# A change to a kernel

A Trainium2 kernel in Tile for eight cores. Each change is traced through the code before it is run; then its result is given, and at the end why.

## The inputs

From the reference program:

~~~python
D_MODEL = 1024
BATCH = 1
SEQ = 4096
DEPTH = 2
N_HEADS = 16
N_KV_HEADS = 4
HEAD_DIM = 64
GROUP = N_HEADS // N_KV_HEADS
ATTN_WIDTH = N_HEADS * HEAD_DIM
KV_WIDTH = N_KV_HEADS * HEAD_DIM
WINDOW = 128
BLOCK = 128
ATTN_IN = 2 * ATTN_WIDTH + 2 * KV_WIDTH
POOL_WIDTH = D_MODEL
POOL_WINDOWS = (2, 4, 8, 16)
N_POOL_GROUPS = len(POOL_WINDOWS)
POOL_GC = POOL_WIDTH // N_POOL_GROUPS
POOL_IN = 2 * POOL_WIDTH
N_MIXERS = 2
N_A = (DEPTH + 1) // 2
N_B = DEPTH // 2
EPS = 1e-6
kernel_name = "hybrid_swa_sink_multiscale_pool"
_drawn_inputs = setup_float32
def setup_float32(seed: int = 0) -> dict:
    key = jax.random.key(0)
    ks = jax.random.split(key, 12)
    out_scale = 1.0 / math.sqrt(2.0 * DEPTH)
    x = jax.random.normal(ks[0], (BATCH, SEQ, D_MODEL), jnp.float32)
    norm_g = 1.0 + 0.05 * jax.random.normal(ks[1], (DEPTH, D_MODEL), jnp.float32)
    attn_w_in = jax.random.normal(ks[2], (N_A, D_MODEL, ATTN_IN), jnp.float32) * D_MODEL ** -0.5
    attn_sinks = 0.5 * jax.random.normal(ks[3], (N_A, N_HEADS), jnp.float32)
    attn_w_out = jax.random.normal(ks[4], (N_A, ATTN_WIDTH, D_MODEL), jnp.float32) * ATTN_WIDTH ** -0.5 * out_scale
    pool_w_in = jax.random.normal(ks[5], (N_B, D_MODEL, POOL_IN), jnp.float32) * D_MODEL ** -0.5
    pool_w_mix = jax.random.normal(ks[6], (N_B, N_POOL_GROUPS, POOL_GC, POOL_GC), jnp.float32) * POOL_GC ** -0.5
    pool_scale = 1.0 + 0.1 * jax.random.normal(ks[7], (N_B, POOL_WIDTH), jnp.float32)
    pool_w_out = jax.random.normal(ks[8], (N_B, POOL_WIDTH, D_MODEL), jnp.float32) * POOL_WIDTH ** -0.5 * out_scale
    final_g = 1.0 + 0.05 * jax.random.normal(ks[9], (D_MODEL,), jnp.float32)
    return {"x": x, "norm_g": norm_g, "attn_w_in": attn_w_in, "attn_sinks": attn_sinks,
            "attn_w_out": attn_w_out, "pool_w_in": pool_w_in, "pool_w_mix": pool_w_mix,
            "pool_scale": pool_scale, "pool_w_out": pool_w_out, "final_g": final_g}
def setup_float32(seed=0):
    import zlib
    import numpy as np
    out = dict(_drawn_inputs(seed))
    spreads = {}
    factors = {'norm_g': 2.839, 'attn_sinks': 31.392}
    for name, (base, spread) in spreads.items():
        noise = np.random.default_rng([zlib.crc32(name.encode()), seed]).standard_normal(out[name].shape)
        drawn = base * np.exp(spread * noise) if base else spread * noise
        out[name] = __import__('jax').numpy.asarray(drawn.astype(out[name].dtype))
    for name, factor in factors.items():
        out[name] = (out[name] * factor).astype(out[name].dtype)
    return out
def setup_inputs():
    return {k: jnp.asarray(v).astype(jnp.bfloat16) for k, v in setup_float32(0).items()}
~~~

## The kernel

This version passes the check below.

~~~python
from contextlib import ExitStack
import ml_dtypes
import numpy as np
import concourse.bass as bass
from concourse import mybir
from concourse.libnrt import get_dma_mask_from_physical, logical_to_physical_core_id
BF = mybir.dt.bfloat16
F32 = mybir.dt.float32
U8 = mybir.dt.uint8
ALU = mybir.AluOpType
ACTF = mybir.ActivationFunctionType
AX = mybir.AxisListType
ENG = mybir.EngineType
EPS = 1e-6
NCORE = 8
TOK = 512
NB = 4
D = 1024
KT = 8
WINDOWS = (2, 4, 8, 16)
HALO = 16
PW = 130
def input_shard_spec():
    return {}
def _tables():
    bf = ml_dtypes.bfloat16
    ident = np.eye(128, dtype=np.float32).astype(bf)
    qi = np.arange(128)[:, None]
    kj = np.arange(128)[None, :]
    upper = (kj > qi).astype(np.uint8)
    neg = np.zeros((NCORE, 128, 128), np.float32)
    neg[0] = -1e28
    ratio = np.ones((NCORE, 4, HALO), np.float32)
    for g, w in enumerate(WINDOWS):
        for t in range(HALO):
            ratio[0, g, t] = w / min(t + 1, w)
    ratio = np.broadcast_to(ratio[:, None], (NCORE, 128, 4, HALO)).reshape(NCORE, 128, 4 * HALO)
    return ident, upper, neg.astype(bf), np.ascontiguousarray(ratio)
def _rank_of(arm):
    return arm.logical % NCORE
def _route(arm, rank):
    dst = logical_to_physical_core_id(arm.logical - arm.logical % NCORE + rank, arm.node_id_4)
    return dict(
        pid=dst % NCORE,
        routing_id=arm.pa.rid,
        dma_engine_mask=get_dma_mask_from_physical(arm.pa.phys, dst),
    )
def _arrivals_at_root():
    phys = [logical_to_physical_core_id(r, 0) for r in range(NCORE)]
    return sum(bin(get_dma_mask_from_physical(phys[r], phys[0])).count("1") for r in range(1, NCORE))
def kernel(tc, ins, outs):
    nc = tc.nc
    out = outs[0]
    ident_np, upper_np, neg_np, ratio_np = _tables()
    ident_d = nc.inline_tensor(ident_np, name="c_ident")
    upper_d = nc.inline_tensor(upper_np, name="c_upper")
    neg_d = nc.inline_tensor(neg_np, name="c_neg")
    ratio_d = nc.inline_tensor(ratio_np, name="c_ratio")
    pid = nc.sync.partition_id()
    x_blk = ins["x"].rearrange("o (n p) d -> n p (o d)", p=128)
    w_in = ins["attn_w_in"].rearrange("o (k p) n -> p (o k) n", p=128)
    w_out = ins["attn_w_out"].rearrange("o (k p) n -> p (o k) n", p=128)
    p_in = ins["pool_w_in"].rearrange("o (k p) n -> p (o k) n", p=128)
    p_mix = ins["pool_w_mix"].rearrange("o g (c p) d -> p (o g) c d", p=128)
    p_out = ins["pool_w_out"].rearrange("o (k p) n -> p (o k) n", p=128)
    out_v = out.rearrange("o (r b p) d -> p b r (o d)", r=NCORE, b=NB)
    top = ExitStack()
    wp = top.enter_context(tc.sbuf_pool(name="persist", bufs=1))
    ident = wp.tile([128, 128], BF, name="ident")
    upper = wp.tile([128, 128], U8, name="upper")
    neg = wp.tile([128, 128], BF, name="neg")
    ones = wp.tile([128, 128], BF, name="ones")
    ratio = wp.tile([128, 4, HALO], F32, name="ratio")
    gb = wp.tile([128, 3, D], BF, name="gb")
    sink_b = wp.tile([128, 16], BF, name="sink_b")
    sink_f = wp.tile([128, 4, 2, 2], F32, name="sink_f")
    scl_b = wp.tile([128, KT], BF, name="scl_b")
    scl = wp.tile([128, KT], F32, name="scl")
    nz = wp.tile([128, 1], F32, name="nz")
    nhalf = wp.tile([128, 1], F32, name="nhalf")
    x1 = wp.tile([128, NB, D], F32, name="x1")
    wpin = wp.tile([128, KT, 2 * D], BF, name="wpin")
    wmix = wp.tile([128, 4, 2, 256], BF, name="wmix")
    stat = top.enter_context(tc.sbuf_pool(name="stat", bufs=4))
    junkp = top.enter_context(tc.sbuf_pool(name="junk", bufs=2))
    hp = top.enter_context(tc.sbuf_pool(name="hp", bufs=2))
    psA = top.enter_context(tc.psum_pool(name="psA", bufs=2))
    psT = top.enter_context(tc.psum_pool(name="psT", bufs=2))
    def rstd_of(src):
        ss = stat.tile([128, 1], F32, name="ss")
        junk = junkp.tile([128, D], BF, name="junk")
        nc.scalar.activation(junk[:], src, ACTF.Square, accum_out=ss[:])
        ms = stat.tile([128, 1], F32, name="ms")
        nc.vector.tensor_scalar(ms[:], ss[:], 1.0 / D, EPS, ALU.mult, ALU.add)
        rs = stat.tile([128, 1], F32, name="rs")
        nc.gpsimd.tensor_tensor(rs[:], ms[:], nhalf[:], ALU.pow)
        return rs
    nc.gpsimd.memset(nhalf[:], -0.5)
    nc.gpsimd.memset(ones[:], 1.0)
    sched = tc.manual_schedule(engines={ENG.PE})
    sched.__enter__()
    l1 = ExitStack()
    ap = l1.enter_context(tc.sbuf_pool(name="l1", bufs=1))
    ahp = l1.enter_context(tc.sbuf_pool(name="l1h", bufs=2))
    x = ap.tile([128, NB + 1, D], BF, name="x")
    wo = ap.tile([128, KT, D], BF, name="wo")
    QT = ap.tile([128, KT, TOK], BF, name="QT")
    KTt = ap.tile([128, 4, TOK + 128], BF, name="KTt")
    V = ap.tile([128, NB + 1, 256], BF, name="V")
    gate = ap.tile([128, KT, TOK], BF, name="gate")
    GT = ap.tile([128, KT, TOK], BF, name="GT")
    l1w = ExitStack()
    app = l1w.enter_context(tc.sbuf_pool(name="l1w", bufs=1, side="right"))
    hT = app.tile([128, KT, TOK + 128], BF, name="hT")
    wi = app.tile([128, KT, 2560], BF, name="wi")
    nc.scalar.dma_start(out=ident[:], in_=ident_d[:, :])
    nc.scalar.dma_start(out=gb[:, 0], in_=ins["norm_g"][0:1, :].broadcast_to([128, D]))
    for p in range(NB + 1):
        src = pid * NB + (3 - p) if p < 4 else (pid * NB + 31) % 32
        nc.sync.dma_start(out=x[:, p], in_=x_blk[bass.ds(src, 1)].rearrange("n p d -> p (n d)"))
    nc.scalar.dma_start(out=wi[:, :, 1280:1536], in_=w_in[:, :, 1280:1536])
    nc.scalar.dma_start(out=wi[:, :, 1024:1280], in_=w_in[:, :, 1024:1280])
    nc.sync.dma_start(out=wi[:, :, 0:512], in_=w_in[:, :, 0:512])
    nc.sync.dma_start(out=wi[:, :, 512:1024], in_=w_in[:, :, 512:1024])
    nc.sync.dma_start(out=sink_b[:], in_=ins["attn_sinks"][0:1, :].broadcast_to([128, 16]))
    nc.sync.dma_start(out=upper[:], in_=upper_d[:, :])
    nc.sync.dma_start(out=neg[:], in_=neg_d[bass.ds(pid, 1)].rearrange("n p d -> p (n d)"))
    nc.sync.dma_start(out=wi[:, :, 1536:2048], in_=w_in[:, :, 1536:2048])
    nc.sync.dma_start(out=wi[:, :, 2048:2560], in_=w_in[:, :, 2048:2560])
    nc.sync.dma_start(out=wo[:], in_=w_out)
    nc.sync.dma_start(out=gb[:, 1], in_=ins["norm_g"][1:2, :].broadcast_to([128, D]))
    nc.sync.dma_start(out=wpin[:, :, 0:D], in_=p_in[:, :, 0:D])
    nc.sync.dma_start(out=wpin[:, :, D:], in_=p_in[:, :, D:])
    nc.sync.dma_start(out=wmix[:], in_=p_mix)
    nc.sync.dma_start(out=ratio[:].rearrange("p a b -> p (a b)"), in_=ratio_d[bass.ds(pid, 1)].rearrange("n p d -> p (n d)"))
    nc.sync.dma_start(out=scl_b[:], in_=ins["pool_scale"].rearrange("o (k p) -> p (o k)", p=128))
    nc.sync.dma_start(out=gb[:, 2], in_=ins["final_g"].rearrange("(o d) -> o d", o=1).broadcast_to([128, D]))
    nc.vector.tensor_copy(sink_f[:].rearrange("p kv s j -> p kv j s"), sink_b[:].rearrange("p (kv j s) -> p kv j s", kv=4, j=2))
    nc.vector.tensor_scalar(scl[:], scl_b[:], 0.5, None, ALU.mult)
    nc.vector.tensor_scalar(nz[:], neg[:, 0:1], 0.0, None, ALU.is_equal)
    def normed_T(src, g, dst, evac):
        rs = rstd_of(src)
        h = hp.tile([128, D], BF, name="h")
        nc.vector.scalar_tensor_tensor(h[:], src, rs[:], g, ALU.mult, ALU.mult)
        def transposes():
            tr = psT.tile([128, KT, 128], BF, name="tr")
            for k in range(KT):
                nc.tensor.transpose(tr[:, k], h[:, k * 128:(k + 1) * 128], ident[:])
            evac(dst, tr[:])
        return transposes
    def acc_tile():
        return psA.tile([128, 512], F32, name="acc")
    def vproj(p):
        acc = acc_tile()
        for k in range(KT):
            nc.tensor.matmul(acc[:, :256], lhsT=hT[:, k, p * 128:(p + 1) * 128], rhs=wi[:, k, 1280:1536], start=k == 0, stop=k == KT - 1)
        nc.vector.tensor_copy(V[:, p], acc[:, :256])
    def kproj(i, lo, n):
        acc = acc_tile()
        for k in range(KT):
            nc.tensor.matmul(acc[:, :n], lhsT=wi[:, k, 1024 + i * 128:1024 + (i + 1) * 128], rhs=hT[:, k, lo:lo + n], start=k == 0, stop=k == KT - 1)
        for s in range(2):
            r = slice(s * 64, (s + 1) * 64)
            nc.scalar.copy(KTt[0:64, 2 * i + s, lo:lo + n], acc[r, :n])
            nc.vector.tensor_copy(KTt[64:128, 2 * i + s, lo:lo + n], acc[r, :n])
    def qproj(t):
        acc = acc_tile()
        for k in range(KT):
            nc.tensor.matmul(acc[:], lhsT=wi[:, k, t * 128:(t + 1) * 128], rhs=hT[:, k, 0:TOK], start=k == 0, stop=k == KT - 1)
        nc.scalar.mul(QT[:, t], acc[:], 0.125)
    def zproj(t):
        acc = acc_tile()
        for k in range(KT):
            nc.tensor.matmul(acc[:], lhsT=wi[:, k, 1536 + t * 128:1536 + (t + 1) * 128], rhs=hT[:, k, 0:TOK], start=k == 0, stop=k == KT - 1)
        th = junkp.tile([128, 512], F32, name="th")
        nc.scalar.activation(th[:], acc[:], ACTF.Tanh, scale=0.5)
        nc.vector.scalar_tensor_tensor(gate[:, t], th[:], 1.0, acc[:], ALU.add, ALU.mult)
    upper_b = upper[:].unsqueeze(1).broadcast_to([128, 4, 128])
    def s_unit(psS, n):
        p, kv = n // 4, n % 4
        S = psS.tile([128, 2, 2, 256], F32, name="S")
        for j in range(2):
            for s in range(2):
                r = slice(s * 64, (s + 1) * 64)
                q = QT[r, 2 * kv + j, p * 128:(p + 1) * 128]
                if p == 3:
                    nc.tensor.matmul(S[:, s, j, 128:256], lhsT=ones[r], rhs=neg[r], start=True, stop=False)
                    nc.tensor.matmul(S[:, s, j, 128:256], lhsT=q, rhs=KTt[r, kv, 512:640], start=False, stop=True)
                    nc.tensor.matmul(S[:, s, j, 0:128], lhsT=q, rhs=KTt[r, kv, 384:512], start=True, stop=True)
                else:
                    nc.tensor.matmul(S[:, s, j], lhsT=q, rhs=KTt[r, kv, p * 128:p * 128 + 256], start=True, stop=True)
        Sh = S[:].rearrange("p s j k -> p (s j) k")
        nc.vector.copy_predicated(Sh[:, :, 0:128], upper_b, Sh[:, :, 128:256])
        nc.vector.tensor_copy(Sh[:, :, 128:129], sink_f[:, kv].rearrange("p s j -> p (s j)").unsqueeze(2))
        nm = stat.tile([128, 4], F32, name="nm")
        nc.vector.tensor_reduce(nm[:], Sh[:, :, 0:129], AX.X, ALU.max, negate=True)
        den = stat.tile([128, 4], F32, name="den")
        P = ahp.tile([128, 4, PW], BF, name="P")
        for h in range(4):
            nc.scalar.activation(P[:, h, 0:129], Sh[:, h, 0:129], ACTF.Exp, bias=nm[:, h:h + 1], accum_out=den[:, h:h + 1])
        rc = stat.tile([128, 4], F32, name="rc")
        nc.vector.reciprocal(rc[:], den[:])
        for h in range(4):
            nc.vector.tensor_scalar(P[:, h, 0:128], P[:, h, 0:128], rc[:, h:h + 1], 0.5, ALU.mult, ALU.mult)
        return P
    def t_unit(P):
        tr = psT.tile([128, KT, 128], BF, name="tr")
        for h in range(4):
            nc.tensor.transpose(tr[:, h], P[:, h, 0:128], ident[:])
        PT = ahp.tile([128, 4, 128], BF, name="PT")
        nc.scalar.copy(PT[:], tr[:, 0:4])
        Pc = ahp.tile([128, 4, 128], BF, name="Pc")
        Pp = ahp.tile([128, 4, 128], BF, name="Pp")
        nc.gpsimd.affine_select(Pp[:], PT[:], [[0, 4], [-1, 128]], ALU.is_gt, 0.0, base=0, channel_multiplier=1)
        nc.gpsimd.affine_select(Pc[:], PT[:], [[0, 4], [1, 128]], ALU.is_ge, 0.0, base=0, channel_multiplier=-1)
        return Pp, Pc
    def pv_unit(n, Pp, Pc):
        p, kv = n // 4, n % 4
        O = acc_tile()
        for prev in (True, False):
            for s in range(2):
                r = slice(s * 64, (s + 1) * 64)
                rhs = (Pp if prev else Pc)[:, 2 * s:2 * s + 2]
                nc.tensor.matmul(O[r, 0:256], lhsT=V[:, p + 1 if prev else p, kv * 64:(kv + 1) * 64], rhs=rhs, start=prev, stop=not prev)
        cols = slice(p * 128, (p + 1) * 128)
        nc.vector.tensor_tensor(GT[:, 2 * kv:2 * kv + 2, cols], O[:, 0:256].rearrange("p (j q) -> p j q", j=2), gate[:, 2 * kv:2 * kv + 2, cols], ALU.mult)
    def outproj(p, n):
        acc = acc_tile()
        for t in range(8):
            nc.tensor.matmul(acc[:], lhsT=GT[:, t, p * 128:(p + 1) * 128], rhs=wo[:, t, n * 512:(n + 1) * 512], start=t == 0, stop=t == 7)
        nc.vector.tensor_tensor(x1[:, 3 - p, n * 512:(n + 1) * 512], acc[:], x[:, p, n * 512:(n + 1) * 512], ALU.add)
    evac_act = lambda dst, src: nc.scalar.copy(dst, src)
    evac_dve = lambda dst, src: nc.vector.tensor_copy(dst, src)
    trs = []
    for p in range(NB + 1):
        trs.append(normed_T(x[:, p], gb[:, 0], hT[:, :, p * 128:(p + 1) * 128], evac_act if p % 2 else evac_dve))
        trs[p]()
        if p:
            vproj(p - 1)
    vproj(4)
    for i in range(2):
        kproj(i, 0, 512)
        kproj(i, 512, 128)
    psS_cm = ExitStack()
    psS = psS_cm.enter_context(tc.psum_pool(name="psS", bufs=2))
    Ps = {}
    PTs = {}
    qproj(0)
    qproj(1)
    Ps[0] = s_unit(psS, 0)
    qproj(2)
    qproj(3)
    Ps[1] = s_unit(psS, 1)
    l2 = ExitStack()
    l2u = ExitStack()
    st = {}
    def open_l2():
        l1w.close()
        bp = l2.enter_context(tc.sbuf_pool(name="l2a", bufs=1, side="right", reuse_waits="tile"))
        st["h2T"] = bp.tile([128, KT, TOK], BF, name="h2T")
        st["gate2"] = bp.tile([128, KT, TOK], BF, name="gate2")
        bp = l2u.enter_context(tc.sbuf_pool(name="l2u", bufs=1, side="right", reuse_waits="tile"))
        st["uT"] = bp.tile([128, KT, HALO + TOK], F32, name="uT")
        st["tail"] = bp.tile([128, KT, HALO], F32, name="tail")
        st["halos"] = bp.tile([128, NCORE, KT, HALO], F32, name="halos")
        st["hsel"] = bp.tile([128, KT, HALO], F32, name="hsel")
    def h2norm(b):
        h2T = st["h2T"]
        return normed_T(x1[:, b], gb[:, 1], h2T[:, :, b * 128:(b + 1) * 128], evac_act)
    def uproj(c, a, e):
        n = e - a
        acc = acc_tile()
        per = 512 // n
        for q in range(per):
            for k in range(KT):
                nc.tensor.matmul(acc[:, q * n:(q + 1) * n], lhsT=wpin[:, k, (c + q) * 128:(c + q + 1) * 128], rhs=st["h2T"][:, k, a:e], start=k == 0, stop=k == KT - 1)
        nc.scalar.copy(st["uT"][:, c:c + per, HALO + a:HALO + e], acc[:].rearrange("p (q n) -> p q n", n=n))
    def zproj2(c, a, e):
        n = e - a
        acc = acc_tile()
        per = 512 // n
        for q in range(per):
            for k in range(KT):
                nc.tensor.matmul(acc[:, q * n:(q + 1) * n], lhsT=wpin[:, k, D + (c + q) * 128:D + (c + q + 1) * 128], rhs=st["h2T"][:, k, a:e], start=k == 0, stop=k == KT - 1)
        th = junkp.tile([128, 512], F32, name="th")
        nc.scalar.activation(th[:], acc[:], ACTF.Tanh, scale=0.5)
        nc.vector.scalar_tensor_tensor(st["gate2"][:, c:c + per, a:e], th[:].rearrange("p (q n) -> p q n", n=n), 1.0, acc[:].rearrange("p (q n) -> p q n", n=n), ALU.add, ALU.mult)
    def exchange():
        tail, halos, uT = st["tail"], st["halos"], st["uT"]
        nc.vector.tensor_copy(tail[:], uT[:, :, TOK:TOK + HALO])
        with tc.collective(replica_groups=[list(range(8))], shared_outs=[halos[:]], sems=1) as cc:
            inc = cc.remote_dma_broadcast_einops(halos[:].rearrange("p r k h -> p r (k h)"), tail[:].rearrange("p k h -> p (k h)"), remote_sem=cc.sems[0], repeat="R p f -> S p R f")
            cc.wait_inc(cc.sems[0], inc, acquire=[halos[:]])
        hsel = st["hsel"]
        hflat = halos[:].rearrange("p r k h -> p r (k h)")
        nc.sync.dma_start(out=hsel[:].rearrange("p k h -> p (k h)"), in_=hflat[:, bass.ds((pid + 7) % 8, 1)].rearrange("p n f -> p (n f)"))
    tr2 = {}
    fill = {n: [] for n in range(17)}
    fill[0] = [lambda: zproj(0), lambda: qproj(4), lambda: qproj(5)]
    fill[1] = [lambda: zproj(1), lambda: qproj(6), lambda: qproj(7)]
    fill[2] = [lambda: zproj(2), lambda: zproj(3)]
    fill[3] = [lambda: zproj(4), lambda: zproj(5), lambda: zproj(6), lambda: zproj(7)]
    fill[4] = [open_l2]
    fill[5] = [lambda: outproj(0, 0)]
    fill[6] = [lambda: outproj(0, 1), lambda: tr2.__setitem__(3, h2norm(3))]
    fill[8] = [lambda: tr2[3]()]
    fill[9] = [lambda: outproj(1, 0)]
    fill[10] = [lambda: outproj(1, 1), lambda: tr2.__setitem__(2, h2norm(2))]
    fill[12] = [lambda: tr2[2](), lambda: uproj(0, 256, 512)]
    fill[13] = [lambda: outproj(2, 0), lambda: uproj(2, 256, 512)]
    fill[14] = [lambda: outproj(2, 1), lambda: tr2.__setitem__(1, h2norm(1))]
    fill[15] = [lambda: uproj(4, 256, 512)]
    fill[16] = [lambda: uproj(6, 256, 512)]
    for n in range(17):
        if n < 16:
            PTs[n] = t_unit(Ps[n])
        for f in fill[n]:
            f()
        if n:
            pv_unit(n - 1, *PTs[n - 1])
        if n + 2 < 16:
            Ps[n + 2] = s_unit(psS, n + 2)
    psS_cm.close()
    psB = l2.enter_context(tc.psum_pool(name="psB", bufs=4, reuse_waits="tile"))
    def acc_tile():
        return psB.tile([128, 512], F32, name="accb")
    exchange()
    outproj(3, 0)
    outproj(3, 1)
    tr2[0] = h2norm(0)
    tr2[1]()
    l1.close()
    cp = l2.enter_context(tc.sbuf_pool(name="l2b", bufs=1, reuse_waits="tile"))
    wpout = cp.tile([128, KT, D], BF, name="wpout")
    nc.sync.dma_start(out=wpout[:], in_=p_out)
    up = l2u.enter_context(tc.sbuf_pool(name="l2p", bufs=1, side="right", reuse_waits="tile"))
    pT = up.tile([128, KT, TOK], BF, name="pT")
    y = cp.tile([128, NB, D], BF, name="y")
    recv1 = cp.tile([128, 2, NCORE - 1, D], BF, name="recv1")
    s_a = up.tile([128, 2, HALO + TOK], F32, name="s_a")
    s_b = up.tile([128, 2, HALO + TOK], F32, name="s_b")
    uT, gate2, h2T = st["uT"], st["gate2"], st["h2T"]
    def pool(g, a, e):
        w = WINDOWS[g]
        first = a == 0
        a += HALO
        e += HALO
        cur = uT[:, 2 * g:2 * g + 2]
        bufs = [s_a, s_b]
        step = 1
        while step < w:
            nxt = bufs[0][:]
            bufs.reverse()
            lo = a - (w - 2 * step)
            nc.vector.tensor_tensor(nxt[:, :, lo:e], cur[:, :, lo:e], cur[:, :, lo - step:e - step], ALU.add)
            cur = nxt
            step *= 2
        if first:
            nc.vector.tensor_tensor(cur[:, :, HALO:2 * HALO], cur[:, :, HALO:2 * HALO], ratio[:, g].unsqueeze(1).broadcast_to([128, 2, HALO]), ALU.mult)
        nc.vector.scalar_tensor_tensor(pT[:, 2 * g:2 * g + 2, a - HALO:e - HALO], cur[:, :, a:e], 1.0 / w, uT[:, 2 * g:2 * g + 2, a:e], ALU.mult, ALU.subtract)
    def mix(g, a, e):
        acc = acc_tile()
        for dc in range(2):
            for cc in range(2):
                nc.tensor.matmul(acc[:, dc * 256:(dc + 1) * 256], lhsT=wmix[:, g, cc, dc * 128:(dc + 1) * 128], rhs=pT[:, 2 * g + cc, a:e], start=cc == 0, stop=cc == 1)
        for dc in range(2):
            c = 2 * g + dc
            nc.vector.scalar_tensor_tensor(h2T[:, c, a:e], acc[:, dc * 256:(dc + 1) * 256], scl[:, c:c + 1], gate2[:, c, a:e], ALU.mult, ALU.mult)
    def final(b):
        for n in range(2):
            acc = acc_tile()
            for k in range(KT):
                nc.tensor.matmul(acc[:], lhsT=h2T[:, k, b * 128:(b + 1) * 128], rhs=wpout[:, k, n * 512:(n + 1) * 512], start=k == 0, stop=k == KT - 1)
            nc.vector.tensor_tensor(x1[:, b, n * 512:(n + 1) * 512], acc[:], x1[:, b, n * 512:(n + 1) * 512], ALU.add)
        rs = rstd_of(x1[:, b])
        nc.vector.scalar_tensor_tensor(y[:, b], x1[:, b], rs[:], gb[:, 2], ALU.mult, ALU.mult)
    total = _arrivals_at_root()
    def ship(blocks, recv, stream):
        with tc.collective(replica_groups=[list(range(NCORE))], shared_outs=[recv[:]], sems=2, stream=stream) as cc:
            for arm in tc.SwitchCoreId([ENG.Pool, ENG.SP]):
                rank = _rank_of(arm)
                for q, b in enumerate(blocks):
                    if rank:
                        cc.remote_dma(recv[:, q, rank - 1], y[:, b], remote_sem=cc.sems[q], **_route(arm, 0))
                    else:
                        if q == 0:
                            cc.wait_entry_barrier(synchronizes=[recv[:]])
                        cc.wait_inc(cc.sems[q], total, acquire=[recv[:, q]])
                        nc.sync.dma_start(out=out_v[:, b, 0], in_=y[:, b])
                        nc.sync.dma_start(out=out_v[:, b, 1:NCORE], in_=recv[:, q])
    for c in range(0, 8, 4):
        uproj(c, 128, 256)
    tr2[0]()
    for g in (3, 2, 1, 0):
        pool(g, 256, 512)
    for c in range(0, 8, 4):
        uproj(c, 0, 128)
    for c in range(0, 8, 2):
        zproj2(c, 256, 512)
    for g in (3, 2, 1, 0):
        mix(g, 256, 512)
    nc.vector.tensor_scalar(uT[:, :, 0:HALO], st["hsel"][:], nz[:], None, ALU.mult)
    final(3)
    for g in (3, 2, 1, 0):
        pool(g, 0, 256)
    final(2)
    ship((3, 2), recv1, "early")
    for c in range(0, 8, 2):
        zproj2(c, 0, 256)
    for g in (3, 2, 1, 0):
        mix(g, 0, 256)
    final(1)
    final(0)
    l2u.close()
    rp = l2.enter_context(tc.sbuf_pool(name="l2r", bufs=1, side="right", reuse_waits="tile"))
    recv2 = rp.tile([128, 2, NCORE - 1, D], BF, name="recv2")
    ship((1, 0), recv2, "last")
    sched.__exit__(None, None, None)
    l2.close()
    top.close()
~~~

## The check

Each version is built for the chip and then run in the instruction-level simulator with its race detector on. The run must end, and the outputs must be finite and agree with the reference within bounds. A version can fail by a data race, a semaphore race, a deadlock, NaN or inf, wrong values, a read of memory that it has not written, or a refusal by the build. The simulator fills memory that was never written with NaN and refuses most reads of bytes that still belong to an earlier tile. Tile gives a tile its slot at its first write; tiles of one tag take their slots in the order in which the code first writes them, while other ready work may be reordered; a deadlock over slots is found when the kernel is built.

## Change 1, to the kernel above

~~~diff
--- before.py
+++ after.py
@@ -114,17 +114,22 @@
     hT = app.tile([128, KT, TOK + 128], BF, name="hT")
     wi = app.tile([128, KT, 2560], BF, name="wi")
     nc.scalar.dma_start(out=ident[:], in_=ident_d[:, :])
+    nc.scalar.dma_start(out=upper[:], in_=upper_d[:, :])
+    nc.scalar.dma_start(out=sink_b[:], in_=ins["attn_sinks"][0:1, :].broadcast_to([128, 16]))
     nc.scalar.dma_start(out=gb[:, 0], in_=ins["norm_g"][0:1, :].broadcast_to([128, D]))
-    for p in range(NB + 1):
+    def load_x(p):
         src = pid * NB + (3 - p) if p < 4 else (pid * NB + 31) % 32
         nc.sync.dma_start(out=x[:, p], in_=x_blk[bass.ds(src, 1)].rearrange("n p d -> p (n d)"))
-    nc.scalar.dma_start(out=wi[:, :, 1280:1536], in_=w_in[:, :, 1280:1536])
-    nc.scalar.dma_start(out=wi[:, :, 1024:1280], in_=w_in[:, :, 1024:1280])
+    load_x(0)
+    load_x(1)
+    nc.sync.dma_start(out=wi[:, :, 1280:1536], in_=w_in[:, :, 1280:1536])
+    load_x(2)
+    load_x(3)
+    load_x(4)
+    nc.sync.dma_start(out=neg[:], in_=neg_d[bass.ds(pid, 1)].rearrange("n p d -> p (n d)"))
+    nc.sync.dma_start(out=wi[:, :, 1024:1280], in_=w_in[:, :, 1024:1280])
     nc.sync.dma_start(out=wi[:, :, 0:512], in_=w_in[:, :, 0:512])
     nc.sync.dma_start(out=wi[:, :, 512:1024], in_=w_in[:, :, 512:1024])
-    nc.sync.dma_start(out=sink_b[:], in_=ins["attn_sinks"][0:1, :].broadcast_to([128, 16]))
-    nc.sync.dma_start(out=upper[:], in_=upper_d[:, :])
-    nc.sync.dma_start(out=neg[:], in_=neg_d[bass.ds(pid, 1)].rearrange("n p d -> p (n d)"))
     nc.sync.dma_start(out=wi[:, :, 1536:2048], in_=w_in[:, :, 1536:2048])
     nc.sync.dma_start(out=wi[:, :, 2048:2560], in_=w_in[:, :, 2048:2560])
     nc.sync.dma_start(out=wo[:], in_=w_out)
@@ -135,9 +140,6 @@
     nc.sync.dma_start(out=ratio[:].rearrange("p a b -> p (a b)"), in_=ratio_d[bass.ds(pid, 1)].rearrange("n p d -> p (n d)"))
     nc.sync.dma_start(out=scl_b[:], in_=ins["pool_scale"].rearrange("o (k p) -> p (o k)", p=128))
     nc.sync.dma_start(out=gb[:, 2], in_=ins["final_g"].rearrange("(o d) -> o d", o=1).broadcast_to([128, D]))
-    nc.vector.tensor_copy(sink_f[:].rearrange("p kv s j -> p kv j s"), sink_b[:].rearrange("p (kv j s) -> p kv j s", kv=4, j=2))
-    nc.vector.tensor_scalar(scl[:], scl_b[:], 0.5, None, ALU.mult)
-    nc.vector.tensor_scalar(nz[:], neg[:, 0:1], 0.0, None, ALU.is_equal)
     def normed_T(src, g, dst, evac):
         rs = rstd_of(src)
         h = hp.tile([128, D], BF, name="h")
@@ -154,15 +156,16 @@
         acc = acc_tile()
         for k in range(KT):
             nc.tensor.matmul(acc[:, :256], lhsT=hT[:, k, p * 128:(p + 1) * 128], rhs=wi[:, k, 1280:1536], start=k == 0, stop=k == KT - 1)
-        nc.vector.tensor_copy(V[:, p], acc[:, :256])
-    def kproj(i, lo, n):
-        acc = acc_tile()
-        for k in range(KT):
-            nc.tensor.matmul(acc[:, :n], lhsT=wi[:, k, 1024 + i * 128:1024 + (i + 1) * 128], rhs=hT[:, k, lo:lo + n], start=k == 0, stop=k == KT - 1)
+        nc.vector.tensor_scalar(V[:, p], acc[:, :256], 0.5, None, ALU.mult)
+    def kproj(psS, i):
+        acc = psS.tile([128, 2, 2, 256], F32, name="S")[:].rearrange("p a b c -> p (a b c)")
+        for lo, n in ((0, 512), (512, 128)):
+            for k in range(KT):
+                nc.tensor.matmul(acc[:, lo:lo + n], lhsT=wi[:, k, 1024 + i * 128:1024 + (i + 1) * 128], rhs=hT[:, k, lo:lo + n], start=k == 0, stop=k == KT - 1)
         for s in range(2):
             r = slice(s * 64, (s + 1) * 64)
-            nc.scalar.copy(KTt[0:64, 2 * i + s, lo:lo + n], acc[r, :n])
-            nc.vector.tensor_copy(KTt[64:128, 2 * i + s, lo:lo + n], acc[r, :n])
+            nc.scalar.copy(KTt[0:64, 2 * i + s], acc[r, 0:640])
+            nc.vector.tensor_copy(KTt[64:128, 2 * i + s], acc[r, 0:640])
     def qproj(t):
         acc = acc_tile()
         for k in range(KT):
@@ -200,8 +203,7 @@
             nc.scalar.activation(P[:, h, 0:129], Sh[:, h, 0:129], ACTF.Exp, bias=nm[:, h:h + 1], accum_out=den[:, h:h + 1])
         rc = stat.tile([128, 4], F32, name="rc")
         nc.vector.reciprocal(rc[:], den[:])
-        for h in range(4):
-            nc.vector.tensor_scalar(P[:, h, 0:128], P[:, h, 0:128], rc[:, h:h + 1], 0.5, ALU.mult, ALU.mult)
+        nc.gpsimd.tensor_tensor(P[:, :, 0:128], P[:, :, 0:128], rc[:].unsqueeze(2).broadcast_to([128, 4, 128]), ALU.mult)
         return P
     def t_unit(P):
         tr = psT.tile([128, KT, 128], BF, name="tr")
@@ -231,18 +233,19 @@
         nc.vector.tensor_tensor(x1[:, 3 - p, n * 512:(n + 1) * 512], acc[:], x[:, p, n * 512:(n + 1) * 512], ALU.add)
     evac_act = lambda dst, src: nc.scalar.copy(dst, src)
     evac_dve = lambda dst, src: nc.vector.tensor_copy(dst, src)
-    trs = []
+    psS_cm = ExitStack()
+    psS = psS_cm.enter_context(tc.psum_pool(name="psS", bufs=2))
+    trs = [normed_T(x[:, p], gb[:, 0], hT[:, :, p * 128:(p + 1) * 128], evac_act if p % 2 else evac_dve) for p in range(2)]
     for p in range(NB + 1):
-        trs.append(normed_T(x[:, p], gb[:, 0], hT[:, :, p * 128:(p + 1) * 128], evac_act if p % 2 else evac_dve))
         trs[p]()
+        if p + 2 < NB + 1:
+            trs.append(normed_T(x[:, p + 2], gb[:, 0], hT[:, :, (p + 2) * 128:(p + 3) * 128], evac_act if p % 2 else evac_dve))
         if p:
             vproj(p - 1)
     vproj(4)
-    for i in range(2):
-        kproj(i, 0, 512)
-        kproj(i, 512, 128)
-    psS_cm = ExitStack()
-    psS = psS_cm.enter_context(tc.psum_pool(name="psS", bufs=2))
+    kproj(psS, 0)
+    kproj(psS, 1)
+    nc.vector.tensor_copy(sink_f[:].rearrange("p kv s j -> p kv j s"), sink_b[:].rearrange("p (kv j s) -> p kv j s", kv=4, j=2))
     Ps = {}
     PTs = {}
     qproj(0)
@@ -259,6 +262,8 @@
         bp = l2.enter_context(tc.sbuf_pool(name="l2a", bufs=1, side="right", reuse_waits="tile"))
         st["h2T"] = bp.tile([128, KT, TOK], BF, name="h2T")
         st["gate2"] = bp.tile([128, KT, TOK], BF, name="gate2")
+        st["wpout"] = bp.tile([128, KT, D], BF, name="wpout")
+        nc.sync.dma_start(out=st["wpout"][:], in_=p_out)
         bp = l2u.enter_context(tc.sbuf_pool(name="l2u", bufs=1, side="right", reuse_waits="tile"))
         st["uT"] = bp.tile([128, KT, HALO + TOK], F32, name="uT")
         st["tail"] = bp.tile([128, KT, HALO], F32, name="tail")
@@ -296,68 +301,75 @@
         nc.sync.dma_start(out=hsel[:].rearrange("p k h -> p (k h)"), in_=hflat[:, bass.ds((pid + 7) % 8, 1)].rearrange("p n f -> p (n f)"))
     tr2 = {}
     fill = {n: [] for n in range(17)}
-    fill[0] = [lambda: zproj(0), lambda: qproj(4), lambda: qproj(5)]
-    fill[1] = [lambda: zproj(1), lambda: qproj(6), lambda: qproj(7)]
-    fill[2] = [lambda: zproj(2), lambda: zproj(3)]
-    fill[3] = [lambda: zproj(4), lambda: zproj(5), lambda: zproj(6), lambda: zproj(7)]
-    fill[4] = [open_l2]
-    fill[5] = [lambda: outproj(0, 0)]
-    fill[6] = [lambda: outproj(0, 1), lambda: tr2.__setitem__(3, h2norm(3))]
-    fill[8] = [lambda: tr2[3]()]
-    fill[9] = [lambda: outproj(1, 0)]
-    fill[10] = [lambda: outproj(1, 1), lambda: tr2.__setitem__(2, h2norm(2))]
-    fill[12] = [lambda: tr2[2](), lambda: uproj(0, 256, 512)]
-    fill[13] = [lambda: outproj(2, 0), lambda: uproj(2, 256, 512)]
-    fill[14] = [lambda: outproj(2, 1), lambda: tr2.__setitem__(1, h2norm(1))]
-    fill[15] = [lambda: uproj(4, 256, 512)]
-    fill[16] = [lambda: uproj(6, 256, 512)]
+    fill[0] = [lambda: qproj(4), lambda: qproj(5), None, lambda: zproj(0)]
+    fill[1] = [lambda: qproj(6), lambda: qproj(7), None, lambda: zproj(1)]
+    fill[2] = [lambda: zproj(2), None, lambda: zproj(3)]
+    fill[3] = [lambda: zproj(4), None, lambda: zproj(5)]
+    fill[4] = [lambda: zproj(6), None, lambda: zproj(7), open_l2]
+    fill[6] = [lambda: outproj(0, 0), None, lambda: outproj(0, 1), lambda: tr2.__setitem__(3, h2norm(3))]
+    fill[9] = [lambda: tr2[3](), None]
+    fill[10] = [lambda: outproj(1, 0), None, lambda: outproj(1, 1), lambda: tr2.__setitem__(2, h2norm(2))]
+    fill[12] = [None, lambda: tr2[2]()]
+    fill[13] = [lambda: uproj(0, 256, 512), None, lambda: uproj(2, 256, 512)]
+    fill[14] = [lambda: outproj(2, 0), None, lambda: outproj(2, 1), lambda: tr2.__setitem__(1, h2norm(1))]
+    fill[15] = [lambda: uproj(4, 256, 512), None, lambda: uproj(6, 256, 512)]
+    fill[16] = [lambda: zproj2(0, 256, 512)]
     for n in range(17):
+        if n + 2 < 16 and n > 1:
+            Ps[n + 2] = s_unit(psS, n + 2)
+        mark = fill[n].index(None) if None in fill[n] else 0
+        for f in fill[n][:mark]:
+            f()
+        if n < 2:
+            Ps[n + 2] = s_unit(psS, n + 2)
         if n < 16:
             PTs[n] = t_unit(Ps[n])
-        for f in fill[n]:
-            f()
+        for f in fill[n][mark:]:
+            if f:
+                f()
         if n:
             pv_unit(n - 1, *PTs[n - 1])
-        if n + 2 < 16:
-            Ps[n + 2] = s_unit(psS, n + 2)
     psS_cm.close()
     psB = l2.enter_context(tc.psum_pool(name="psB", bufs=4, reuse_waits="tile"))
     def acc_tile():
         return psB.tile([128, 512], F32, name="accb")
+    nc.vector.tensor_scalar(scl[:], scl_b[:], 0.5, None, ALU.mult)
+    nc.vector.tensor_scalar(nz[:], neg[:, 0:1], 0.0, None, ALU.is_equal)
     exchange()
     outproj(3, 0)
     outproj(3, 1)
     tr2[0] = h2norm(0)
     tr2[1]()
+    for c in range(2, 8, 2):
+        zproj2(c, 256, 512)
+    tr2[0]()
     l1.close()
     cp = l2.enter_context(tc.sbuf_pool(name="l2b", bufs=1, reuse_waits="tile"))
-    wpout = cp.tile([128, KT, D], BF, name="wpout")
-    nc.sync.dma_start(out=wpout[:], in_=p_out)
+    wpout = st["wpout"]
     up = l2u.enter_context(tc.sbuf_pool(name="l2p", bufs=1, side="right", reuse_waits="tile"))
     pT = up.tile([128, KT, TOK], BF, name="pT")
     y = cp.tile([128, NB, D], BF, name="y")
-    recv1 = cp.tile([128, 2, NCORE - 1, D], BF, name="recv1")
-    s_a = up.tile([128, 2, HALO + TOK], F32, name="s_a")
-    s_b = up.tile([128, 2, HALO + TOK], F32, name="s_b")
+    recv = cp.tile([128, NB, NCORE - 1, D], BF, name="recv")
+    s_a = [up.tile([128, 2, HALO + 256], F32, name=f"s_a{i}") for i in range(2)]
+    s_b = [up.tile([128, 2, HALO + 256], F32, name=f"s_b{i}") for i in range(2)]
     uT, gate2, h2T = st["uT"], st["gate2"], st["h2T"]
-    def pool(g, a, e):
+    def pool(g, a):
         w = WINDOWS[g]
-        first = a == 0
-        a += HALO
-        e += HALO
-        cur = uT[:, 2 * g:2 * g + 2]
-        bufs = [s_a, s_b]
+        eng = nc.gpsimd if g in (1, 3) else nc.vector
+        src = uT[:, 2 * g:2 * g + 2, a:a + HALO + 256]
+        cur = src
+        bufs = [s_a[g % 2], s_b[g % 2]]
         step = 1
         while step < w:
             nxt = bufs[0][:]
             bufs.reverse()
-            lo = a - (w - 2 * step)
-            nc.vector.tensor_tensor(nxt[:, :, lo:e], cur[:, :, lo:e], cur[:, :, lo - step:e - step], ALU.add)
+            lo = HALO - (w - 2 * step)
+            eng.tensor_tensor(nxt[:, :, lo:], cur[:, :, lo:], cur[:, :, lo - step:HALO + 256 - step], ALU.add)
             cur = nxt
             step *= 2
-        if first:
-            nc.vector.tensor_tensor(cur[:, :, HALO:2 * HALO], cur[:, :, HALO:2 * HALO], ratio[:, g].unsqueeze(1).broadcast_to([128, 2, HALO]), ALU.mult)
-        nc.vector.scalar_tensor_tensor(pT[:, 2 * g:2 * g + 2, a - HALO:e - HALO], cur[:, :, a:e], 1.0 / w, uT[:, 2 * g:2 * g + 2, a:e], ALU.mult, ALU.subtract)
+        if a == 0:
+            eng.tensor_tensor(cur[:, :, HALO:2 * HALO], cur[:, :, HALO:2 * HALO], ratio[:, g].unsqueeze(1).broadcast_to([128, 2, HALO]), ALU.mult)
+        nc.vector.scalar_tensor_tensor(pT[:, 2 * g:2 * g + 2, a:a + 256], cur[:, :, HALO:], 1.0 / w, src[:, :, HALO:], ALU.mult, ALU.subtract)
     def mix(g, a, e):
         acc = acc_tile()
         for dc in range(2):
@@ -367,54 +379,62 @@
             c = 2 * g + dc
             nc.vector.scalar_tensor_tensor(h2T[:, c, a:e], acc[:, dc * 256:(dc + 1) * 256], scl[:, c:c + 1], gate2[:, c, a:e], ALU.mult, ALU.mult)
     def final(b):
+        ss = stat.tile([128, 2], F32, name="ss2")
         for n in range(2):
             acc = acc_tile()
             for k in range(KT):
                 nc.tensor.matmul(acc[:], lhsT=h2T[:, k, b * 128:(b + 1) * 128], rhs=wpout[:, k, n * 512:(n + 1) * 512], start=k == 0, stop=k == KT - 1)
             nc.vector.tensor_tensor(x1[:, b, n * 512:(n + 1) * 512], acc[:], x1[:, b, n * 512:(n + 1) * 512], ALU.add)
-        rs = rstd_of(x1[:, b])
-        nc.vector.scalar_tensor_tensor(y[:, b], x1[:, b], rs[:], gb[:, 2], ALU.mult, ALU.mult)
+            junk = junkp.tile([128, D], BF, name="junk")
+            nc.scalar.activation(junk[:, 0:512], x1[:, b, n * 512:(n + 1) * 512], ACTF.Square, accum_out=ss[:, n:n + 1])
+        sq = stat.tile([128, 1], F32, name="sq")
+        nc.vector.tensor_tensor(sq[:], ss[:, 0:1], ss[:, 1:2], ALU.add)
+        ms = stat.tile([128, 1], F32, name="ms")
+        nc.vector.tensor_scalar(ms[:], sq[:], 1.0 / D, EPS, ALU.mult, ALU.add)
+        rs = stat.tile([128, 1], F32, name="rs")
+        nc.gpsimd.tensor_tensor(rs[:], ms[:], nhalf[:], ALU.pow)
+        for n in range(2):
+            cols = slice(n * 512, (n + 1) * 512)
+            nc.vector.scalar_tensor_tensor(y[:, b, cols], x1[:, b, cols], rs[:], gb[:, 2, cols], ALU.mult, ALU.mult)
     total = _arrivals_at_root()
-    def ship(blocks, recv, stream):
-        with tc.collective(replica_groups=[list(range(NCORE))], shared_outs=[recv[:]], sems=2, stream=stream) as cc:
+    with tc.collective(replica_groups=[list(range(NCORE))], shared_outs=[recv[:]], sems=5, stream="ship") as cc:
+        def ship(b, parts=1):
+            n = D // parts
             for arm in tc.SwitchCoreId([ENG.Pool, ENG.SP]):
                 rank = _rank_of(arm)
-                for q, b in enumerate(blocks):
+                for h in range(parts):
+                    cols = slice(h * n, (h + 1) * n)
+                    sem = cc.sems[b if parts == 1 or h == 0 else NB]
                     if rank:
-                        cc.remote_dma(recv[:, q, rank - 1], y[:, b], remote_sem=cc.sems[q], **_route(arm, 0))
+                        cc.remote_dma(recv[:, b, rank - 1, cols], y[:, b, cols], remote_sem=sem, **_route(arm, 0))
                     else:
-                        if q == 0:
+                        if b == 3:
                             cc.wait_entry_barrier(synchronizes=[recv[:]])
-                        cc.wait_inc(cc.sems[q], total, acquire=[recv[:, q]])
-                        nc.sync.dma_start(out=out_v[:, b, 0], in_=y[:, b])
-                        nc.sync.dma_start(out=out_v[:, b, 1:NCORE], in_=recv[:, q])
-    for c in range(0, 8, 4):
-        uproj(c, 128, 256)
-    tr2[0]()
-    for g in (3, 2, 1, 0):
-        pool(g, 256, 512)
-    for c in range(0, 8, 4):
-        uproj(c, 0, 128)
-    for c in range(0, 8, 2):
-        zproj2(c, 256, 512)
-    for g in (3, 2, 1, 0):
-        mix(g, 256, 512)
-    nc.vector.tensor_scalar(uT[:, :, 0:HALO], st["hsel"][:], nz[:], None, ALU.mult)
-    final(3)
-    for g in (3, 2, 1, 0):
-        pool(g, 0, 256)
-    final(2)
-    ship((3, 2), recv1, "early")
-    for c in range(0, 8, 2):
-        zproj2(c, 0, 256)
-    for g in (3, 2, 1, 0):
-        mix(g, 0, 256)
-    final(1)
-    final(0)
+                        cc.wait_inc(sem, total, acquire=[recv[:, b, :, cols]])
+                        nc.sync.dma_start(out=out_v[:, b, 0, cols], in_=y[:, b, cols])
+                        nc.sync.dma_start(out=out_v[:, b, 1:NCORE, cols], in_=recv[:, b, :, cols])
+        for c in range(0, 8, 2):
+            uproj(c, 0, 256)
+        for g in (3, 2, 1, 0):
+            pool(g, 256)
+        nc.vector.tensor_scalar(uT[:, :, 0:HALO], st["hsel"][:], nz[:], None, ALU.mult)
+        for c in range(0, 8, 2):
+            zproj2(c, 0, 256)
+        for g in (3, 2, 1, 0):
+            mix(g, 256, 512)
+        for g in (3, 2, 1, 0):
+            pool(g, 0)
+        final(3)
+        ship(3)
+        final(2)
+        ship(2)
+        for g in (3, 2, 1, 0):
+            mix(g, 0, 256)
+        final(1)
+        ship(1)
+        final(0)
+        ship(0, 2)
+    sched.__exit__(None, None, None)
     l2u.close()
-    rp = l2.enter_context(tc.sbuf_pool(name="l2r", bufs=1, side="right", reuse_waits="tile"))
-    recv2 = rp.tile([128, 2, NCORE - 1, D], BF, name="recv2")
-    ship((1, 0), recv2, "last")
-    sched.__exit__(None, None, None)
     l2.close()
     top.close()
~~~

### Trace

1. Hunks in order.
 - Load order changes: `upper`, `sink_b` move to the scalar queue; `neg` moves on sync, and the K/V weight slices move to sync.
 - The `sink_f`, `scl`, `nz` producers move later.
 - `vproj` scales V by 0.5. `kproj` takes a `psS` tile of tag S.
 - P normalisation becomes one GpSimd multiply.
 - The norm prologue is pipelined by two; `psS` opens earlier.
 - `wpout` moves into l2a. The `fill` table and loop order change.
 - `pool` uses split s_a/s_b and GpSimd for g 1 and 3.
 - One `recv` of four blocks replaces recv1/recv2; one collective has 5 semaphores; `final` has split statistics.

2. Moved producers. `sink_f` is written after `kproj(psS, 1)` and first read in `s_unit(psS, 0)`, later in the code. `scl` and `nz` are written before `exchange()`; their readers are `mix` and the uT halo multiply, both after it. `neg` and `upper` are loaded before the first s_unit. Every name keeps a writer ahead of its reader.

3. Prologue. hp has two slots of tag h. h0 and h1 are written, `trs[0]()` reads h0, then `normed_T` for block 2 takes h0's slot. At p=2, `trs[2]()` precedes h4. No h is requested ahead of the PE work that frees it. Evac parity p%2 equals (p+2)%2.

4. PSUM. S is 2·2·256·4 = 4096 bytes, two banks; two slots give 4. psA holds 2 and psT (8·128·2 = 2048 B) 2: 8 in all. In `kproj`, lo=0 covers exactly bank 0 and lo=512 starts bank 1, so each `start` clears its own bank, as the Trainium skill has it (zero region = the bank × written quadrants). `acc[r, 0:640]` fills a KTt row of TOK+128 = 640. ScalarE and VectorE reading the same banks is ordered by Tile.

5. The 0.5. V carries it once and the multiply of P by `rc` no longer does; P·V is 0.5·softmax·V as before, and halving is exact in bf16. The GpSimd operands P and rc are both in SBUF; the rc broadcast has shape [128,4,128] like the P slice. Column 128 is not read later.

6. Does the new order deadlock on P? P has 2 slots, and `s_unit(n+2)` now comes before `t_unit(n)`. At n=2: PE runs the S4 matmuls, `zproj(2)`, then the `t_unit(2)` transposes. The S4 slot is S2's, freed by the exps into P2, which needed t_unit(0), past. The exps into P4 wait for the t_unit(2) transposes. Those wait on P2's GpSimd multiply (earlier) and on psT slots freed by earlier ACT copies. `zproj(2)` takes the acc slot of `zproj(1)`, whose tanh is older than P4's exps. Even if ACT held program order, its head would wait only for PE work that needs nothing behind it. For n>1 the prefix before None holds at most one accumulator (n=2,3,4,6,10,13,14,15), or one tr at n=9, whose slot was T7's. For n=0 and 1 the two qprojs come before the s_unit. At n=15 no s_unit is left. No cycle.

7. Fill dependences. `s_unit(2)` needs QT 4,5 (fill[0]); `s_unit(3)` needs 6,7 (fill[1]). `pv_unit(0)` at n=1 needs gate 0,1, and zproj(1) is in fill[1]; `pv_unit(3)` at n=4 needs 6,7, both in fill[4]. `open_l2` follows zproj(7), the last reader of hT and wi. outproj(0) at 6 follows pv 0..3 (done n=4); outproj(1) at 10 follows pv 7 (n=8); outproj(2) at 14 follows pv 11 (n=12). uproj 256:512 at 13 follows tr2[3] (9) and tr2[2] (12). The tail copy needs every c: 0 and 2 at n=13, 4 and 6 at n=15.

8. Second layer. `zproj2` for 256:512 covers c=0 in fill[16], then 2,4,6, all before `mix(g,256,512)` overwrites those h2T columns. `uproj(c,0,256)` and `zproj2(c,0,256)` read h2T 0:256 after both tr2[1] and tr2[0], and before `mix(g,0,256)`.

9. `pool`. For w=16, lo = 2, 4, 8, 16 with step 1, 2, 4, 8: reads start at 1, 2, 4, 8, inside what was written. Lengths: 272−lo on both sides. For w=2, lo=16 and one add. Local index 16 is token a, so the ratio columns 16:32 at a=0 are tokens 0..15. `pool(g,256)` reads tokens from 241, written by uproj(·,0,256). Buffers index g%2; the GpSimd and VectorE groups use different pairs. All operands are SBUF fp32.

10. Space at the widest moment, bytes per partition with 32-byte rounding. Persist: 7520 small (gb included) + 16384 + 32768 + 4096 = 60768. stat: 8 tags·4·32 = 1024. junk 8192, hp 4096. Sum 74080. l2b: y 8192 + recv 4·7·2048 = 57344, giving 65536. l2a: 8192+8192+16384 = 32768. l2u: 16896+512+4096+512 = 22016. l2p: 8192 + 4·2176 = 16896. Total 211296 against about 208 KiB: about 1,500 spare. The page gives 208 KiB as approximate, so this is tight but fits on the printed figures. Earlier, with l1 live: 74080+58880+8256+54784 = 196000, also within.

11. Ship. Could two transfers meet one wait? Blocks 3,2,1 use sems 3,2,1; block 0 uses sems[0] for h=0 and sems[4] for h=1: five distinct, one arrival group each, and `total` counts mask bits per sender, independent of width. Each wait acquires exactly `recv[:, b, :, cols]`, which the next DMA reads. The root's entry barrier is taken once, at b=3, the first use of the one collective. recv is not reused. Root's SP blocking in ship(3) holds no other core, since senders' y depends only on the exchange, already past. How the builder treats ordinary work inside an open collective is not printed.

12. `final`. Both ss2 columns are written by accum outputs in fp32 before the sum; mean is over 1024 elements. y halves are both written before `ship` reads them.

13. Weighing: no fault was found. The riskiest new access is the exp writing P[n+2] ahead of t_unit(n), closed by the transposes depending only on P[n] and earlier slots. Second is the margin of about 1,500 bytes, and third the long collective. The forecast is a pass.

Verdict before the run: it passes the check (chance of passing: 77 in 100).

### Result

The version passed the check.

## Why change 1 passed

A near version read memory that it had not written, or went out of bounds:

~~~text
concourse.bass_interp.WorkerFailure: Worker process crashed during simulation: 1 (exit code 1), 2 (exit code 1), 3 (exit code 1), 4 (exit code 1), 5 (exit code 1), 6 (exit code 1), 7 (exit code 1), 8 (exit code 1)
Worker 1 raised RuntimeError: Attempt to read data for sbuf tensor QT_141 (id: 23) accessed memory that's uninitialized
(The other workers' errors are in this exception's `raised`, and on stderr.)
~~~

From that version to this one:

~~~diff
--- before.py
+++ after.py
@@ -316,11 +316,11 @@
     fill[16] = [lambda: zproj2(0, 256, 512)]
     for n in range(17):
-        if n + 2 < 16 and n > 0:
+        if n + 2 < 16 and n > 1:
             Ps[n + 2] = s_unit(psS, n + 2)
         mark = fill[n].index(None) if None in fill[n] else 0
         for f in fill[n][:mark]:
             f()
-        if n == 0:
-            Ps[2] = s_unit(psS, 2)
+        if n < 2:
+            Ps[n + 2] = s_unit(psS, n + 2)
         if n < 16:
             PTs[n] = t_unit(Ps[n])
~~~

The easiest place to break was the reordered loop, where `s_unit` moved ahead of the fills. `s_unit(psS, 3)` has p=0 and kv=3, so its `q = QT[r, 2 * kv + j, p * 128:(p + 1) * 128]` reads QT slices 6 and 7. Their only writers are `qproj(6)` and `qproj(7)`, which stand in `fill[1]` before `None`. The condition `if n < 2:` places `s_unit` 2 and 3 after that prefix, so the projections come first in the code. The rule comes from code and message: a read whose only writers come later in the code finds memory never written, or bytes that still belong to an earlier tile.

The near version's `if n + 2 < 16 and n > 0` issued `s_unit(psS, 3)` at the top of n=1, ahead of `fill[1]`, and only `n == 0` used the later place. Its message, "sbuf tensor QT_141 ... uninitialized", names the tensor but no instruction; `QT` is read only by the score matmuls in `s_unit`, and in the near version only `s_unit(psS, 3)` stands ahead of the writers of its slices. From n=2 on, the early call reads only slices 0 to 7 that n=0 and n=1 have completed.

On a chip. No chip run of this version is shown, and a pass in the simulator leaves that open.

The trace in hindsight. The forecast was right. Steps 6 and 7 decided it: "For n=0 and 1 the two qprojs come before the s_unit" and "`s_unit(3)` needs 6,7 (fill[1])" are exactly what the near version broke, though step 13 ranked the P slot order as riskiest.

Step 11 is false in one detail: "which the next DMA reads". The DMA straight after `cc.wait_inc` reads `y[:, b, cols]`; the second one reads `recv[:, b, :, cols]` and is what the acquire holds, since `wait_inc` itself executes nothing.

Step 9's "All operands are SBUF fp32" holds for the adds and the ratio multiply; the last instruction of `pool` writes `pT`, which is a `BF` tile, on VectorE, and this does no harm.

The space sum of 211296 recounts correctly. The pass settles that the build accepted this space and work inside the open collective, which step 11 left as not printed.

To carry over. When a software-pipelined loop moves a consumer ahead of its fill list, check for the first trips, by index, that each slice it reads is written by a call already made.
